# A change to a kernel

A Trainium2 kernel in raw Bass. Each change is traced through the code before it is run; then its result is given, and at the end why.

## The inputs

From the reference program:

~~~python
D_MODEL = 1024
BATCH = 1
SEQ = 512
DEPTH = 1
CHUNK = 64
N_MEM = 256
EPS = 1e-6
ROPE_THETA = 10000.0
NEG = -1e30
A_HEADS = 4
A_DK = 64
A_DV = 2 * A_DK
A_QK_W = A_HEADS * 2 * A_DK
A_WIDTH = A_HEADS * A_DV
Q_BLOCK = 128
B_HEADS = 8
B_DH = 64
B_WIDTH = B_HEADS * B_DH
B_LEFT_CHUNKS = 8
B_MAX_REL = 256
X_HEADS = 4
X_DH = D_MODEL // X_HEADS
D_FF = -(-(8 * D_MODEL) // (3 * 256)) * 256
OFF_QA = 0
OFF_KA = OFF_QA + A_QK_W
OFF_VA = OFF_KA + A_QK_W
OFF_QB = OFF_VA + A_WIDTH
OFF_KB = OFF_QB + B_WIDTH
OFF_VB = OFF_KB + B_WIDTH
OFF_GA = OFF_VB + B_WIDTH
OFF_GB = OFF_GA + D_MODEL
IN_COLS = OFF_GB + D_MODEL
GRID_W = 64
CTX_LEN = 256
D_HYENA = 512
D_GLA = D_MODEL - D_HYENA
GLA_HEADS = 4
GLA_DK = D_GLA // 2
GLA_DV = D_GLA
GLA_HEAD_DK = GLA_DK // GLA_HEADS
GLA_HEAD_DV = GLA_DV // GLA_HEADS
GATE_RANK = 16
GATE_NORMALIZER = 16.0
GLA_CHUNK = 64
SHORT_CONV = 3
FILTER_EMB = 33
FILTER_BANDS = (FILTER_EMB - 1) // 2
FILTER_HIDDEN = 64
FAST_DECAY_PCT = 0.3
def setup_inputs(seed=0):
    out = dict(first_inputs(seed))
    for name, value in second_inputs(seed + 1).items():
        if name != "x":
            out[name + "_2"] = value
    return out
def setup_inputs(seed=0):
    import zlib
    import numpy as np
    out = dict(_drawn_inputs(seed))
    spreads = {}
    factors = {'lam_k1': 3.595,
     'lam_q2': 3.807,
     'rel_bias': 8.0,
     'norm_cross_g': 8.0,
     'norm_mem_g': 6.595,
     'ctx_2': 3.68,
     'c_ctx_2': 4.791,
     'conv_b_2': 3.777,
     'gk_b_fwd_2': 8.0,
     'gk_w_bwd_2': 3.787,
     'gk_b_bwd_2': 8.0,
     'gla_norm_2': 8.0,
     'norm_ffn_g': 5.65,
     'norm_mlp_2': 3.799}
    for name, (base, spread) in spreads.items():
        noise = np.random.default_rng([zlib.crc32(name.encode()), seed]).standard_normal(out[name].shape)
        drawn = base * np.exp(spread * noise) if base else spread * noise
        out[name] = __import__('jax').numpy.asarray(drawn.astype(out[name].dtype))
    for name, factor in factors.items():
        out[name] = (out[name] * factor).astype(out[name].dtype)
    return out
~~~

## The kernel

This version passes the check below. Parts that the changes do not touch are left out, as marked.

~~~python
import collections
from contextlib import ExitStack
import concourse.bass as bass
import numpy as np
from concourse import mybir
ALU = mybir.AluOpType
ACT = mybir.ActivationFunctionType
AX = mybir.AxisListType
F32 = mybir.dt.float32
F32R = mybir.dt.float32r
P = 128
D = 1024
DT = D // P
S = 512
ST = S // P
MEM = 256
EPS = 1e-6
NEG = -1e30
CHUNK = 64
NCH = S // CHUNK
A_HEADS, A_DK = 4, 64
B_HEADS, B_DH = 8, 64
X_HEADS = 4
# ... lines 24 to 26 left out
LAM_INIT = 0.8 - 0.6
MAX_REL = 256
REL = 2 * MAX_REL + 1
# ... lines 30 to 46 left out
SLOTS = 3
SLAB_KT = 8
VEC_ROWS = [("norm_mix_g", 8), ("norm_cross_g", 8), ("norm_mem_g", 8), ("norm_ffn_g", 8),
# ... lines 50 to 53 left out
VEC_AT, _at = {}, 0
for _name, _n in VEC_ROWS:
    VEC_AT[_name] = _at
    _at += _n
VECS = _at
VEC_SPLIT = VEC_AT["b_ada_2"]
# ... lines 60 to 65 left out
        self.slot, self.turn = u % SLOTS, u // SLOTS
# ... lines 67 to 69 left out
        self.eng, self.sem, self.n = eng, sem, 0
# ... lines 71 to 75 left out
    def step(self, ins):
        self.mark(ins)
        self.settle()
def build(nc, t, out):
    ctx = ExitStack()
    with ctx:
        top = [16896]
        def place(name, shape, dt=F32, at=None):
            size = int(np.prod(shape[1:])) * 4
            if at is None:
                at = top[0]
                top[0] += (size + 31) // 32 * 32
            assert at + size <= 229344, (name, at + size)
            return nc.alloc_sbuf_tensor_at(name, shape, dt, offset=at)
        def sem(name):
            return ctx.enter_context(nc.semaphore(name))
        raw = [place(f"raw{i}", [P, SLAB_KT, P]) for i in range(SLOTS)]
        WH = [place(f"WH{i}", [P, SLAB_KT, P], F32R) for i in range(SLOTS)]
        WL = [place(f"WL{i}", [P, SLAB_KT, P], F32R) for i in range(SLOTS)]
        x_at = top[0]
        x = place("x", [P, DT, S])
        h_at = top[0]
        hH = place("hH", [P, DT, S], F32R)
        hL = place("hL", [P, DT, S], F32R)
        r_at = top[0]
        r = place("r", [P, S])
        acc = place("acc", [P, S])
        tmp = [place(f"tmp{i}", [P, S]) for i in range(4)]
# ... lines 104 to 110 stand in the diff
        mod = place("mod", [P, 48, 2])
        gain = place("gain", [P, 4, DT])
        lam_s = place("lam_s", [P, 8])
        tiny = place("tiny", [P, 16])
        warm = place("warm", [P, 1])
        tok_r = place("tok_r", [P, 12])
        head_r4 = place("head_r4", [P, G_HEADS, ST])
        nrm = place("nrm", [P, HT])
        gate_w = place("gate_w", [2 * RANK, 2, 256])
        Z = (top[0] + 511) // 512 * 512
        def z(name, kb, shape, dt=F32):
            return place(name, shape, dt, at=Z + int(kb * 1024))
        def hz(name, kb, shape, dt=F32):
# ... lines 124 to 131 left out
        tok = z("tok", 48, [P, ST, D])
        rope = z("rope", 64, [P, 2, S])
        vecload = z("vecload", 68, [P, 2, P])
        lam_parts = z("lam_parts", 70, [P, 4, A_DK])
# ... lines 136 to 142 stand in the diff
        attB = [z(f"attB{i}", kb, [P, ST, S]) for i, kb in enumerate((8, 32))]
        pB = [z(f"pB{i}", 96 + 2 * i, [P, S]) for i in range(4)]
        yaH = z("yaH", 80, [P, 4, S], F32R)
# ... lines 146 to 160 left out
        oH = z("oH", 0, [P, DT, S], F32R)
        oL = z("oL", 16, [P, DT, S], F32R)
# ... lines 163 to 231 left out
        ps = ctx.enter_context(nc.psum_tensor("ps", [P, 8, S], F32))
        def bank(i, n=S, m=P):
            return ps[0:m, i, 0:n]
        mod_dram = nc.dram_tensor("mod_rows_dram", (4, 6 * D), F32, kind="Internal")
        x_dram = nc.dram_tensor("x_kept_dram", (P, DT, S), F32, kind="Internal")
        bias_dram = nc.dram_tensor("bias_ext", (B_HEADS, 768), F32, kind="Internal")
# ... lines 238 to 303 left out
        at = {(un.stage.name, un.i): un for un in U_}
        outs, in_bank, made = 0, {}, collections.Counter()
        for un in U_:
# ... lines 307 to 312 left out
        def first_u(name):
            return at[name, 0].u
# ... lines 315 to 317 left out
        slab_in = [sem(f"slab_in{i}") for i in range(SLOTS)]
        high_done = sem("high_done")
        low_done = sem("low_done")
        unit_done = sem("unit_done")
        bank_free = sem("bank_free")
        res = {n: sem("res_" + n) for n in
               ("up", "out", "co", "gu", "dn2", "wo", "m1", "m2_3")}
        tok_in, const_in, vec_in, tables_in, rel_in = (
            sem(n) for n in ("tok_in", "const_in", "vec_in", "tables_in", "rel_in"))
        vec_t, vec_ok, x_t, x_sq, x_c, x_acc, stat_sum, stat_v, stat_r = (
# ... lines 328 to 335 stand in the diff
            sem(n) for n in ("cond_ok", "mod_in", "mod_mm", "lam_exp", "lam_ok"))
        row_out = [sem(f"row_out{i}") for i in range(2)]
        scored, maxed, exped, normed, turned, kept, pv_done, pv_out = (
            {k: sem(f"{n}_{k}") for k in ("ab", "c")} for n in
            ("scored", "maxed", "exped", "normed", "turned", "kept", "pv_done", "pv_out"))
        out_a, out_b = sem("out_a"), sem("out_b")
        head_sq, head_mm, head_v, head_r = (sem(n) for n in ("head_sq", "head_mm", "head_v", "head_r"))
        y_ok, silu_done, mem_in, own_v, own_a, mod_ok = (
            sem(n) for n in ("y_ok", "silu_done", "mem_in", "own_v", "own_a", "mod_ok"))
        ctx_in, gla_in, filt_in = (sem(n) for n in ("ctx_in", "gla_in", "filt_in"))
        og_h, yc_ok, yc_h = (sem(n) for n in ("og_h", "yc_ok", "yc_h"))
        h_ok, y_high, head_n = sem("h_ok"), sem("y_high"), sem("head_n")
        mix_high, mem_high, sum_ok, mg_high, o_high, prod_ok, f_high, m_high = (
            sem(n) for n in ("mix_high", "mem_high", "sum_ok", "mg_high", "o_high", "prod_ok", "f_high", "m_high"))
        res_high = {n: sem("high_" + n) for n in ("out", "co")}
        res_sq = {n: sem("square_" + n) for n in ("out", "co", "dn2", "wo", "m2_3")}
        md_t, md_h, md_ok = (sem(n) for n in ("md_t", "md_h", "md_ok"))
        g_mm, g_y, g_ln, g_cum, g_ex, g_arg, g_qk, g_done = (
            sem("gla_" + n) for n in ("mm", "y", "ln", "cum", "ex", "arg", "qk", "done"))
        kend_mm, kend_kept, state_mm, state_ok, fb_mm, att_ok, o_mm, o_sq = (
            sem(n) for n in ("kend_mm", "kend_kept", "state_mm", "state_ok", "fb_mm", "att_ok", "o_mm", "o_sq"))
        gh_v, gh_r, gh_scaled, gh_turned, gh_y = (sem("gla_head_" + n) for n in ("v", "r", "scaled", "turned", "y"))
        f_mm, f_arg, f_sin, f_out = (sem("filt_" + n) for n in ("mm", "arg", "sin", "out"))
        ab_done, ab_sq, ab_h, ab_l, nsum_ok, nrm_mm, nrm_v, nrm_r = (
            sem(n) for n in ("ab_done", "ab_sq", "ab_h", "ab_l", "nsum_ok", "nrm_mm", "nrm_v", "nrm_r"))
# ... lines 361 to 369 left out
        def vcol(name, i=0):
            c = VEC_AT[name]
            return vec[:, c + i:c + i + 1]
# ... lines 373 to 389 left out
        O_STEP, HEAD_STEP, TURN_STEP = (14, 15, 17, 19), (16, 17, 19, 21), (17, 17, 18, 18)
        PAIR_STEP = [1 + FILL.index((at["uu", HT + k], None)) for k in range(HT)]
        def ended_at(s_):
# ... lines 393 to 416 stand in the diff
                        sp.wait_ge(low_done, un.u - (SLOTS - 1))
# ... lines 418 to 424 stand in the diff
            load(first_u("gate"), at["up", 3].u)
            sp.wait_ge(unit_done, first_u("up"))
            sp.dma_start(memtok[:], t["mem"][0].rearrange("(t p) d -> p t d", p=P)).then_inc(mem_in, 16)
            load(at["up", 3].u, at["cq", 3].u)
            sp.wait_ge(bank_free, first_out("cq"))
            sp.dma_start(ctxtok[:], t["ctx_2"][0].rearrange("(t p) d -> p t d", p=P)).then_inc(ctx_in, 16)
            load(at["cq", 3].u, first_u("kp"))
            sp.wait_ge(md_ok, 2 * DT)
            sp.dma_start(masks[:], t["k_square"][3:5].rearrange("k p c -> p k c")).then_inc(gla_in, 16)
            sp.dma_start(reset[:], t["k_reset"]).then_inc(gla_in, 16)
            load(first_u("kp"), len(U_))
            for tt in (2, 0, 3, 1):
                if tt < 2:
                    sp.wait_ge(fin_dve, tt + 1)
                else:
                    sp.wait_ge(fin_act, tt - 1)
                sp.dma_start(out[0][tt * P:(tt + 1) * P, :], final[:, tt, :]).then_inc(fin_out, 16)
            sp.wait_ge(fin_out, 64)
        @block.gpsimd
# ... lines 444 to 463 stand in the diff
                un = U_[u]
                act.wait_ge(slab_in[un.slot], un.turn * 16 + 16)
                if u >= SLOTS:
                    act.wait_ge(unit_done, u - SLOTS + 1)
                s_, n = un.stage, width(un.stage)
                act.activation(WH[un.slot][:, 0:s_.kt, 0:n], raw[un.slot][:, 0:s_.kt, 0:n],
                               ACT.Copy).then_inc(high_done, 1)
            def follow(name, after=None, lo=0):
                for i in range(lo, st[name].n):
                    high(at[name, i].u + SLOTS)
                    if after:
                        after(at[name, i])
# ... lines 476 to 488 stand in the diff
                root_table()
                act.wait_ge(stat_v, stat_no[name] + 1)
                act.activation(dst[:, 0:n], tmp[3][:, 0:n], ACT.Sqrt).then_inc(stat_r, 1)
            def squared(un, g=None, second=None):
# ... lines 493 to 495 left out
                    act.wait_ge(res[name], i - 1)
                act.activation(tmp[i % 2][:], x[:, i, :], ACT.Square).then_inc(res_sq[name], 1)
                if second:
# ... lines 499 to 519 stand in the diff
                    act.activation(dst[:, 0:tt, i * P:(i + 1) * P],
                                   bank(5 + (n0 + i) % 2, tt * P).rearrange("p (t c) -> p t c", c=P),
                                   ACT.Copy).then_inc(v_kept, 1)
                return one
            def values(name, dst, n0, tt=ST):
                one = keep_v(dst, n0, tt)
                for i in range(st[name].n):
                    high(at[name, i].u + SLOTS)
# ... lines 528 to 532 left out
            def exp_ab(g):
                kind, n = item(g)
                nk, k = (n % ST + 1) * P, 2 * (n % 4)
                act.wait_ge(maxed["ab"], g + 1)
                if kind == "a":
                    if n >= 4:
                        act.wait_ge(turned["ab"], g - 3)
                    for c in range(2):
                        ins = act.activation(pA[n % 4][:, c, 0:nk], bank(3 + 2 * (n % 2) + c, nk), ACT.Exp,
                                             bias=tiny[:, k + c:k + c + 1], scale=A_DK ** -0.5,
                                             accum_out=tiny[:, 8 + k + c:9 + k + c])
# ... lines 544 to 547 left out
            def keep_ab(m):
# ... lines 549 to 555 left out
                dst = (attA if kind == "a" else attB)[h % 2]
# ... lines 557 to 604 left out
            def exp_c(n):
# ... lines 606 to 609 left out
                act.activation(pC[n % 4][:], bank(3 + n % 3, MEM), ACT.Exp, bias=tiny[:, k:k + 1], scale=1.0 / 16,
                               accum_out=tiny[:, 8 + k:9 + k]).then_inc(exped["c"], 1)
# ... lines 612 to 756 left out
            def conv_middle(un):
# ... lines 758 to 763 left out
                dst = x0c[:, tile, :] if tile < 4 else wk[:, tile - 4, :] if tile < 8 else tmp[2 + tile % 2][:]
# ... lines 765 to 849 left out
            act.wait_ge(stat_v, stat_no["fin2"] + 1)
            act.activation(tiny[:, 0:4], tiny[:, 0:4], ACT.Sqrt).then_inc(tok_rr, 1)
            act.wait_ge(tok_rr, 3)
            for tt in (2, 3):
                act.activation(final[:, tt, :], final[:, tt, :], ACT.Identity, scale=tiny[:, tt:tt + 1]).then_inc(fin_act, 1)
        @block.tensor
        def _(pe):
            def prep_tile(src, tiles, n0, k):
                if k >= 2:
                    pe.wait_ge(x_c, n0 + k - 1)
# ... lines 860 to 868 stand in the diff
            def token_sums(src, c0):
                for tt in range(ST):
                    ins = pe.matmul(ps[:, 7, c0 + tt:c0 + tt + 1], src[:, tt * P:(tt + 1) * P], ones[:, 0:1],
                                    start=True, stop=True, skip_group_check=True)
                ins.then_inc(stat_sum, 1)
            def spread(b, c0):
                for tt in range(ST):
                    ins = pe.matmul(ps[:, b, tt * P:(tt + 1) * P], tok_r[:, c0 + tt:c0 + tt + 1].to_broadcast([P, P]),
                                    ident[:], start=True, stop=True, skip_group_check=True)
                ins.then_inc(rr_mm, 1)
            def unit(un, rh, rl, n=S, m=P, extra=None):
                pe.wait_ge(high_done, un.u + 1)
# ... lines 881 to 913 left out
            def opening(name, rh, rl, order, ready, group):
                first = [at[name, j] for j in range(group)]
                for un in first:
                    begin(un)
                for c, (value, q) in enumerate(order):
                    if value:
                        pe.wait_ge(ready, value)
                    for un in first:
                        piece(un, rh, rl, [q], c, un.stage.kt)
# ... lines 923 to 925 left out
            def tiles(n0=0, n=DT):
                return [(n0 + k + 1, k) for k in range(n)]
# ... lines 928 to 930 left out
            def turn_final(k):
                pe.wait_ge(fin_h, k + 1)
                if k >= 2:
                    pe.wait_ge(fin_c, k - 1)
# ... lines 935 to 961 stand in the diff
                    if i >= 3:
                        pe.wait_ge(roped, i - 2)
                    pe.matmul(bank(3 + (i - 1) % 2), swap[:], tmp[(i - 1) % 2][:], start=True, stop=True).then_inc(rot_done, 1)
# ... lines 965 to 980 left out
            def score_ab(g):
                kind, n = item(g)
                h, qt = n // ST, n % ST
                nk = (qt + 1) * P
# ... lines 985 to 1001 left out
            def turn_ab(m):
# ... lines 1003 to 1006 left out
                src = pA[n % 4][:, 0, :] if kind == "a" else pB[n % 4][:]
# ... lines 1008 to 1010 left out
            def weigh_ab(head):
                pe.wait_ge(kept["ab"], ST * (head + 1))
                if head < A_HEADS:
# ... lines 1014 to 1016 left out
                    v, c, rows, src = vA, slice(h * P, (h + 1) * P), slice(0, P), attA[h % 2]
                else:
# ... lines 1019 to 1021 left out
                    elif h % 2 == 0:
                        pe.wait_ge(out_b, h // 2)
                    v, c, rows, src = vB, slice(h * B_DH, (h + 1) * B_DH), slice(64 * (h % 2), 64 * (h % 2) + 64), attB[h % 2]
                for b in range(ST):
                    ins = pe.matmul(ps[rows, 2, b * P:S], v[:, b, c], src[:, b, b * P:S],
# ... lines 1027 to 1033 stand in the diff
                    pe.wait_ge(v_kept, 8)
                if g == A_ITEMS:
                    pe.wait_ge(bank_free, at["qkb", 7].out + 1)
                if g < AB:
                    score_ab(g)
                if g in HEAD_STEPS:
                    h = HEAD_STEPS.index(g)
# ... lines 1041 to 1054 left out
            for i in range(2 * DT):
                yh, yl = (ybH, ybL) if i % 2 else (yaH, yaL)
                if i == 0:
                    opening("up", yh, yl, tiles(0, 4), y_ok, 1)
                    continue
                if i == 1:
                    pe.wait_ge(y_ok, DT)
                    pe.wait_ge(mem_in, 16)
                unit(at["up", i], yh, yl)
# ... lines 1064 to 1070 stand in the diff
            stat("cross", res["out"], DT)
            units("mk", memH, memL, MEM, 3)
            values("mv", memH, memL, 8, MEM)
            def score_c(n):
                h, q = n // ST, slice(n % ST * P, (n % ST + 1) * P)
                if n >= 3:
                    pe.wait_ge(exped["c"], n - 2)
# ... lines 1078 to 1082 left out
                ins.then_inc(scored["c"], 1)
            def turn_c(m):
                pe.wait_ge(normed["c"], m + 1)
                if m:
                    pe.wait_ge(kept["c"], m)
                for b in range(2):
                    ins = pe.transpose(ps[:, 7, b * P:(b + 1) * P], pC[m % 4][:, b * P:(b + 1) * P], ident[:])
                ins.then_inc(turned["c"], 1)
            def weigh_c(h):
                pe.wait_ge(kept["c"], ST * (h + 1))
                if h:
                    pe.wait_ge(pv_out["c"], 2 * h)
                for j, b_ in enumerate((2, 6)):
                    c = slice((2 * h + j) * P, (2 * h + j + 1) * P)
                    for b in range(2):
                        ins = pe.matmul(bank(b_), vc[:, b, c], pcT[h % 2][:, b, :], start=(b == 0), stop=(b == 1))
                ins.then_inc(pv_done["c"], 1)
            for i in range(3):
                unit(at["cq", i], hH, hL)
            pe.wait_ge(stat_v, stat_no["cross"] + 1)
            pe.wait_ge(v_kept, 16)
            co0, co1 = at["co", 0], at["co", 1]
            for s_ in range(C_ITEMS + 4):
                if s_ < C_ITEMS:
                    score_c(s_)
                un, part = cross_half(s_)
                if un:
                    half(un, part, hH, hL)
                if s_ == 10:
                    begin(co0)
                    pe.wait_ge(pv_out["c"], 2)
                    piece(co0, oH, oL, (0, 1), 0, DT)
                if s_ == 11:
                    begin(co1)
                    piece(co1, oH, oL, (0, 1), 0, DT)
                if s_ in (14, 16):
                    pe.wait_ge(pv_out["c"], 4)
                    piece(co0 if s_ == 14 else co1, oH, oL, (2, 3), 2, DT)
                if 0 <= s_ - 2 < C_ITEMS:
                    turn_c(s_ - 2)
                m = s_ - 2
                if m >= ST and m % ST == 1:
                    weigh_c(m // ST - 1)
                if s_ == 18:
                    for un in (co0, co1):
                        pe.wait_ge(pv_out["c"], 6)
                        piece(un, oH, oL, (4, 5), 4, DT)
            pe.wait_ge(pv_out["c"], 2 * X_HEADS)
            pe.wait_ge(ctx_in, 16)
            for i in range(DT):
                un = at["co", i]
                if i < 2:
                    piece(un, oH, oL, (6, 7), 6, DT)
# ... lines 1136 to 1142 stand in the diff
                pe.wait_ge(low_done, un.u + 1)
                if i % 4 == 0 and i:
                    pe.wait_ge(row_kept, i // 4)
                for q in range(2):
                    for w in (WH, WL):
                        k = 2 * (i % 4) + q
                        ins = pe.matmul(bank(5, S, 4), cR[:, k, :], wide(w[un.slot])[:, q, :],
                                        start=(k == 0 and w is WH), stop=(k == DT - 1 and w is WL))
                ins.then_inc(unit_done, 1)
# ... lines 1152 to 1375 left out
            for tt in range(ST):
                ins = pe.matmul(ps[:, 7, tt:tt + 1], acc[:, tt * P:(tt + 1) * P], ones[:, 0:1], start=True, stop=True,
                                skip_group_check=True)
            ins.then_inc(stat_sum, 1)
        @block.vector
        def _(dve):
# ... lines 1382 to 1387 left out
            def stat(name, n=S, sum_bank=7):
                dve.wait_ge(stat_sum, stat_no[name] + 1)
                own.step(dve.tensor_scalar(tmp[3][:, 0:n], bank(sum_bank, n), 1.0 / D, EPS, ALU.mult, ALU.add))
                dve.reciprocal(tmp[3][:, 0:n], tmp[3][:, 0:n]).then_inc(stat_v, 1)
            def low(src, g, dh, dl):
# ... lines 1393 to 1431 stand in the diff
                    dve.wait_ge(unit_done, un.u + 1)
                    dve.tensor_tensor(tmp[i % 2][:], bank(un.bank), r[:], ALU.mult).then_inc(bank_free, 1)
                    taken(un)
                if i >= 1:
                    k = i - 1
                    dve.wait_ge(rot_done, k + 1)
                    own.mark(dve.tensor_tensor(tmp[2][:], bank(3 + k % 2), rope[:, 1, :], ALU.mult))
# ... lines 1439 to 1444 stand in the diff
                    dve.tensor_tensor(dst(un.i), bank(un.bank, n), rr[:, 0:n], ALU.mult).then_inc(bank_free, 1)
                return one
            def values(name, c0, rr=r, n=S):
                for i in range(st[name].n):
                    un = at[name, i]
                    dve.wait_ge(unit_done, un.u + 1)
# ... lines 1451 to 1454 left out
            dve.wait_ge(silu_c, 2)
            own.step(dve.tensor_scalar(cR[:, :, 0:2], cS[:], 1.0, None, ALU.mult))
            dve.tensor_tensor(cR[:, :, 2:4], cS[:], cR[:, :, 0:2].bitcast(F32), ALU.subtract).then_inc(cond_ok, 1)
# ... lines 1458 to 1461 left out
            def evict_ab(g):
                un, part = half_at(g)
                if part:
# ... lines 1465 to 1467 left out
                    if un.i == 0:
                        dve.wait_ge(pv_done["ab"], 3)
                    if un.i == 4:
                        dve.wait_ge(pv_done["ab"], 4)
                    gate_tile(un)
            def max_ab(g):
                kind, n = item(g)
                h, qt = n // ST, n % ST
                nk, k = (qt + 1) * P, 2 * (n % 4)
                dve.wait_ge(scored["ab"], g + 1)
                if kind == "a":
                    both = ps[:, 3 + 2 * (n % 2):5 + 2 * (n % 2), 0:nk]
                    own.step(dve.memset(both[0:CHUNK, :, nk - CHUNK:nk], NEG))
                    own.step(dve.tensor_reduce(tiny[:, k:k + 2], both, AX.X, ALU.max))
                    dve.tensor_scalar(tiny[:, k:k + 2], tiny[:, k:k + 2], -(A_DK ** -0.5), None, ALU.mult).then_inc(maxed["ab"], 1)
                else:
# ... lines 1484 to 1490 stand in the diff
            def norm_ab(g):
                kind, n = item(g)
                nk, k = (n % ST + 1) * P, 2 * (n % 4)
                dve.wait_ge(exped["ab"], g + 1)
                if kind == "a":
                    p1, p2 = pA[n % 4][:, 0, 0:nk], pA[n % 4][:, 1, 0:nk]
                    own.step(dve.reciprocal(tiny[:, 8 + k:10 + k], tiny[:, 8 + k:10 + k]))
                    own.step(dve.tensor_scalar(p2, p2, tiny[:, 9 + k:10 + k], lam_s[:, 7:8], ALU.mult, ALU.mult))
                    dve.scalar_tensor_tensor(p1, p1, tiny[:, 8 + k:9 + k], p2, ALU.mult, ALU.add).then_inc(normed["ab"], 1)
                else:
                    own.step(dve.reciprocal(tiny[:, 8 + k:9 + k], tiny[:, 8 + k:9 + k]))
                    p = pB[n % 4][:, 0:nk]
                    dve.tensor_scalar(p, p, tiny[:, 8 + k:9 + k], None, ALU.mult).then_inc(normed["ab"], 1)
            def keep_out(head):
                if head < A_HEADS:
                    dve.wait_ge(pv_done["ab"], head + 1)
# ... lines 1507 to 1512 left out
            def y_low(k):
                src, yh, yl = (qA, yaH, yaL) if k < 4 else (qB, ybH, ybL)
# ... lines 1515 to 1517 left out
            for g in range(STEPS):
# ... lines 1519 to 1528 left out
                if g in HEAD_STEPS:
# ... lines 1530 to 1532 left out
                    dve.reciprocal(tmp[h][:], tmp[h][:]).then_inc(head_v, 1)
                if 39 <= g < 43:
                    h = g - 39
                    dve.wait_ge(head_r, h + 1)
                    dve.scalar_tensor_tensor(qA[:, h, :], qA[:, h, :], vcol("subln_g"), tmp[h][:], ALU.mult, ALU.mult).then_inc(head_n, 1)
            dve.wait_ge(turned["ab"], AB)
# ... lines 1539 to 1545 left out
            def memory_tile(k):
                m = mem_t[k % 2][:]
                dve.wait_ge(x_sq, 8 + k + 1)
# ... lines 1549 to 1555 stand in the diff
                    un = at["up", 2 * k + j]
                    dve.wait_ge(unit_done, un.u + 1)
                    dve.wait_ge(sig_done, 2 * k + j + 1)
# ... lines 1559 to 1566 left out
                rest(both, mgH[:, k, :], mgL[:, k, :]).then_inc(res["up"], 1)
# ... lines 1568 to 1597 left out
            stat("mem", MEM, 6)
            dve.wait_ge(stat_r, 2)
            residual("out", g="norm_cross_g", done="out")
# ... lines 1601 to 1607 stand in the diff
            each("mk", one, 3)
            values("mv", 8, rm, MEM)
            dve.wait_ge(stat_r, stat_no["cross"] + 1)
            query_tile = times_r(lambda i: qc[:, i, :])
            def max_c(n):
                k = 2 * (n % 4)
                dve.wait_ge(scored["c"], n + 1)
                own.step(dve.tensor_reduce(tiny[:, k:k + 1], bank(3 + n % 3, MEM), AX.X, ALU.max))
                dve.tensor_scalar(tiny[:, k:k + 1], tiny[:, k:k + 1], -1.0 / 16, None, ALU.mult).then_inc(maxed["c"], 1)
            def norm_c(n):
                k, p = 2 * (n % 4), pC[n % 4][:]
                dve.wait_ge(exped["c"], n + 1)
                own.step(dve.reciprocal(tiny[:, 8 + k:9 + k], tiny[:, 8 + k:9 + k]))
                dve.tensor_scalar(p, p, tiny[:, 8 + k:9 + k], None, ALU.mult).then_inc(normed["c"], 1)
            def out_c(h):
                dve.wait_ge(pv_done["c"], h + 1)
                dve.wait_ge(o_high, h + 1)
                for j, b_ in enumerate((2, 6)):
                    c = 2 * h + j
                    rest(bank(b_), oH[:, c, :], oL[:, c, :]).then_inc(pv_out["c"], 1)
                dve.wait_ge(pv_out["c"], 2 * h + 2)
            each("cq", query_tile, 0, 3)
            for s_ in range(C_ITEMS + 1):
                if s_ < C_ITEMS:
                    max_c(s_)
                un, part = cross_half(s_ - 1) if s_ else (None, 0)
# ... lines 1634 to 1643 left out
            dve.wait_ge(stat_r, stat_no["ctx"] + 1)
            stat("ffn")
            dve.wait_ge(stat_r, stat_no["ffn"] + 1)
# ... lines 1647 to 1826 left out
            def conv(un):
                tile, b3 = un.i, bank(un.bank).rearrange("p (r c) -> p r c", c=CHUNK)
                dst = x0c[:, tile, :] if tile < 4 else wk[:, tile - 4, :] if tile < 8 else tmp[2 + tile % 2][:]
# ... lines 1830 to 1996 left out
    tt, ff = np.arange(S), np.arange(S)
# ... lines 1998 to 2040 left out
    for i, (shape, dtype) in enumerate(_OUTS):
# ... lines 2042 to 2047 left out
~~~

## The check

Each version is built for the chip and then run in the instruction-level simulator with its race detector on. The run must end, and the outputs must be finite and agree with the reference within bounds. A version can fail by a data race, a semaphore race, a deadlock, NaN or inf, wrong values, a read of memory that it has not written, or a refusal by the build. The simulator fills memory that was never written with NaN and refuses most reads of bytes that still belong to an earlier tile.

## Change 1, to the kernel above

~~~diff
--- before.py
+++ after.py
@@ -104,7 +104,6 @@
         ident = place("ident", [P, P])
         ones = place("ones", [P, P])
         swap = place("swap", [P, P])
-        anti = place("anti", [P, P])
         vec = place("vec", [P, VECS])
         cS = place("cS", [P, DT, 2])
         cR = place("cR", [P, DT, 4], F32R)
@@ -136,7 +135,6 @@
         bias_t = z("bias_t", 80, [P, B_HEADS, S])
         rows = [z(f"rows{i}", kb, [4, S]) for i, kb in enumerate((93, 89))]
         mod_rows = hz("mod_rows", 0, [48, 4, P])
-        hankel = z("hankel", 0, [P, B_HEADS, S])
         rel_ext = z("rel_ext", 16, [B_HEADS, 768])
         attA = [z(f"attA{i}", 48 + 8 * i, [P, ST, S]) for i in range(2)]
         pA = [z(f"pA{i}", 64 + 4 * i, [P, 2, S]) for i in range(4)]
@@ -328,8 +326,8 @@
             sem(n) for n in ("vec_t", "vec_ok", "x_t", "x_sq", "x_c", "x_acc", "stat_sum",
                              "stat_v", "stat_r"))
         row_kept = sem("row_kept")
-        silu_c, rel_ok, rel_out, rel_back, rel_mm, bias_ok = (
-            sem(n) for n in ("silu_c", "rel_ok", "rel_out", "rel_back", "rel_mm", "bias_ok"))
+        silu_c, rel_ok, rel_out, rel_back, r_ok, bias_ok = (
+            sem(n) for n in ("silu_c", "rel_ok", "rel_out", "rel_back", "r_ok", "bias_ok"))
         rot_done, roped, v_turned, v_kept, sig_done = (
             sem(n) for n in ("rot_done", "roped", "v_turned", "v_kept", "sig_done"))
         cond_ok, mod_in, mod_mm, lam_exp, lam_ok = (
@@ -393,24 +391,13 @@
             un, part = FILL[s_ - 1] if 0 < s_ <= len(FILL) else (None, 0)
             return un if part != 0 else None
         block = ctx.enter_context(nc.Block())
-        CONSTS_IN = 16 * 2 + 2
+        CONSTS_IN = 16 + 2
         @block.sync
         def _(sp):
             sp.dma_start(ident[:], t["k_square"][0]).then_inc(tok_in, 16)
-            sp.dma_start(tok[:], t["x"][0].rearrange("(t p) d -> p t d", p=P)).then_inc(tok_in, 16)
-            for k, dst in enumerate((swap, anti)):
-                sp.dma_start(dst[:], t["k_square"][1 + k]).then_inc(const_in, 16)
-            sp.dma_start(rel_ext[:, 0:REL], t["rel_bias"][0]).then_inc(rel_in, 16)
-            for name, n in VEC_ROWS:
-                c = VEC_AT[name]
-                side, c = (0, c) if c < VEC_SPLIT else (1, c - VEC_SPLIT)
-                src = t[name]
-                while len(src.shape) > 1:
-                    src = src.rearrange("a b -> (a b)") if len(src.shape) == 2 else src.rearrange("a b c -> (a b c)")
-                sp.dma_start(vecload[c:c + n, side, :], src.rearrange("(n p) -> n p", p=P)).then_inc(vec_in, 16)
-            sp.dma_start(rope[:], t["k_rope"].rearrange("a p s -> p a s")).then_inc(tables_in, 16)
-            for k, name in enumerate(("lam_q1", "lam_k1", "lam_q2", "lam_k2")):
-                sp.dma_start(lam_parts[:, k, :], t[name][0].partition_broadcast(P)).then_inc(tables_in, 16)
+            for e in range(2):
+                some = slice(e * D // 2, (e + 1) * D // 2)
+                sp.dma_start(tok[:, :, some], t["x"][0].rearrange("(t p) d -> p t d", p=P)[:, :, some]).then_inc(tok_in, 16)
             def load(lo, hi):
                 for un in U_[lo:hi]:
                     if un.u >= SLOTS:
@@ -418,7 +405,13 @@
                     s_ = un.stage
                     dst = wide(raw[un.slot]) if s_.name == "ada" else raw[un.slot][:, 0:s_.kt, 0:width(s_)]
                     sp.dma_start(dst, s_.source(un.i)).then_inc(slab_in[un.slot], 16)
-            load(0, first_u("gate"))
+            load(0, SLOTS)
+            sp.dma_start(rel_ext[:, 0:REL], t["rel_bias"][0]).then_inc(rel_in, 16)
+            sp.dma_start(swap[:], t["k_square"][1]).then_inc(const_in, 16)
+            sp.dma_start(rope[:], t["k_rope"].rearrange("a p s -> p a s")).then_inc(tables_in, 16)
+            for k, name in enumerate(("lam_q1", "lam_k1", "lam_q2", "lam_k2")):
+                sp.dma_start(lam_parts[:, k, :], t[name][0].partition_broadcast(P)).then_inc(tables_in, 16)
+            load(SLOTS, first_u("gate"))
             sp.wait_ge(const_in, CONSTS_IN)
             for d, name in enumerate(("gk_w_fwd_2", "gk_w_bwd_2")):
                 sp.dma_start(gate_w[d * RANK:(d + 1) * RANK, d, :], t[name][0]).then_inc(gla_in, 16)
@@ -444,20 +437,27 @@
         def _(pool):
             pool.memset(ones[:], 1.0).then_inc(const_in, 1)
             pool.memset(gate_w[:], 0.0).then_inc(const_in, 1)
-            pool.wait_ge(rel_ok, 1)
-            pool.dma_start(bias_dram[:, :], rel_ext[:]).then_inc(rel_out, 16)
-            pool.wait_ge(rel_out, 16)
-            pool.dma_start(hankel[:], bass.AP(bias_dram, MAX_REL - P + 1, [[1, P], [768, B_HEADS], [1, S]])).then_inc(rel_back, 16)
             for un in U_:
                 s_, n = un.stage, width(un.stage)
                 pool.wait_ge(high_done, un.u + 1)
                 pool.tensor_tensor(WL[un.slot][:, 0:s_.kt, 0:n], raw[un.slot][:, 0:s_.kt, 0:n],
                                    WH[un.slot][:, 0:s_.kt, 0:n].bitcast(F32),
                                    ALU.subtract).then_inc(low_done, 1)
+                if un.u == SLOTS - 1:
+                    pool.wait_ge(rel_ok, 1)
+                    pool.dma_start(bias_dram[:, :], rel_ext[:]).then_inc(rel_out, 16)
+                    pool.wait_ge(rel_out, 16)
+                    pool.dma_start(bias_t[:], bass.AP(bias_dram, MAX_REL - P + 1, [[1, P], [768, B_HEADS], [1, S]])).then_inc(rel_back, 16)
         @block.scalar
         def _(act):
             own = Own(act, own_a)
-            act.wait_ge(const_in, CONSTS_IN)
+            for name, n in VEC_ROWS:
+                c = VEC_AT[name]
+                side, c = (0, c) if c < VEC_SPLIT else (1, c - VEC_SPLIT)
+                src = t[name]
+                while len(src.shape) > 1:
+                    src = src.rearrange("a b -> (a b)") if len(src.shape) == 2 else src.rearrange("a b c -> (a b c)")
+                act.dma_start(vecload[c:c + n, side, :], src.rearrange("(n p) -> n p", p=P)).then_inc(vec_in, 16)
             def high(u):
                 if u >= len(U_):
                     return
@@ -476,13 +476,10 @@
             def prep_tile(n, n0, k, dst, squares):
                 act.wait_ge(x_t, n0 + k + 1)
                 if k >= 2:
-                    act.wait_ge(x_acc, n0 + k - 1)
+                    act.wait_ge(x_acc, n0 - DT + k - 1)
                 act.activation(dst, bank(3 + k % 2, n), ACT.Copy).then_inc(x_c, 1)
                 act.wait_ge(x_c, n0 + k + 1)
                 act.activation(squares[k % 2][:, 0:n], dst, ACT.Square).then_inc(x_sq, 1)
-            def prep(tiles, n0, keep):
-                for k in range(DT):
-                    prep_tile(tiles * P, n0, k, keep[:, k, :], tmp[2:4])
             def root_table():
                 own.step(act.activation(warm[:], ones[:, 0:1], ACT.Sqrt))
             def stat(name, dst, n=S):
@@ -499,21 +496,33 @@
                     act.activation(tmp[2 + i % 2][:], x[:, i, :], ACT.Square, scale=vcol(second, i)).then_inc(res_sq[name], 1)
                 if g:
                     act.activation(hH[:, i, :], x[:, i, :], ACT.Identity, scale=vcol(g, i)).then_inc(res_high[name], 1)
-            prep(ST, 0, x)
+            def tok_square(e, tt):
+                act.activation(tmp[2 * e][:], tok[:, tt, e * S:(e + 1) * S], ACT.Square,
+                               accum_out=tok_r[:, 4 * e + tt:4 * e + tt + 1]).then_inc(x_sq, 1)
+                act.wait_ge(x_sq, ST * e + tt + 1)
+            act.wait_ge(tok_in, 32)
+            for tt in range(ST):
+                tok_square(0, tt)
             act.wait_ge(vec_ok, 1)
             for k in range(DT):
-                act.activation(hH[:, k, :], x[:, k, :], ACT.Identity, scale=vcol("norm_mix_g", k)).then_inc(mix_high, 1)
-            stat("x", r)
-            for u in range(SLOTS):
-                high(u)
-            for h in range(B_HEADS):
-                act.wait_ge(rel_mm, h + 1)
-                act.activation(bias_t[:, h, :], bank(5 + h % 2), ACT.Copy, scale=float(B_DH) ** 0.5).then_inc(bias_ok, 1)
+                act.wait_ge(x_t, k + 1)
+                act.activation(hH[:, k, :], bank(3 + k % 4), ACT.Identity, scale=vcol("norm_mix_g", k)).then_inc(mix_high, 1)
+                if k in (1, 2, 4):
+                    high((1, 2, 4).index(k))
+            act.wait_ge(tok_in, 48)
+            for tt in range(ST):
+                tok_square(1, tt)
+            act.wait_ge(const_in, CONSTS_IN)
+            root_table()
+            act.wait_ge(stat_v, 1)
+            act.activation(tok_r[:, 0:4], tok_r[:, 0:4], ACT.Sqrt).then_inc(stat_r, 1)
+            act.wait_ge(stat_sum, 1)
+            act.activation(r[:], bank(7), ACT.Copy).then_inc(r_ok, 1)
+            follow("rope")
             act.activation(cS[:, :, 0], vec[:, VEC_AT["c_2"]:VEC_AT["c_2"] + DT], ACT.Silu).then_inc(silu_c, 1)
             act.activation(cS[:, :, 1], vec[:, VEC_AT["c_ctx_2"]:VEC_AT["c_ctx_2"] + DT], ACT.Silu).then_inc(silu_c, 1)
             act.wait_ge(lam_ok, 2)
             act.activation(lam_s[:, 2:4], lam_s[:, 0:2], ACT.Exp).then_inc(lam_exp, 1)
-            follow("rope")
             def keep_v(dst, n0, tt=ST):
                 def one(i):
                     act.wait_ge(v_turned, n0 + i + 1)
@@ -860,9 +869,6 @@
                 for i in range(tiles):
                     ins = pe.transpose(ps[:, 3 + k % 2, i * P:(i + 1) * P], src[:, i, k * P:(k + 1) * P], ident[:])
                 ins.then_inc(x_t, 1)
-            def prep(src, tiles, n0):
-                for k in range(DT):
-                    prep_tile(src, tiles, n0, k)
             def stat(name, ready, value, n=S):
                 pe.wait_ge(ready, value)
                 pe.matmul(bank(7, n), ones[:], acc[:, 0:n], start=True, stop=True).then_inc(stat_sum, 1)
@@ -935,27 +941,52 @@
                 for i in range(ST):
                     ins = pe.transpose(ps[:, 3 + k % 2, i * P:(i + 1) * P], tmp[2 + k % 2][:, i * P:(i + 1) * P], ident[:])
                 ins.then_inc(fin_t, 1)
+            def token_tile(k):
+                if k >= 4:
+                    pe.wait_ge(x_c, k - 3)
+                for i in range(ST):
+                    ins = pe.transpose(ps[:, 3 + k % 4, i * P:(i + 1) * P], tok[:, i, k * P:(k + 1) * P], ident[:])
+                ins.then_inc(x_t, 1)
+            def start_high(j, c):
+                un = at["rope", j]
+                if c == 0:
+                    pe.wait_ge(high_done, un.u + 1)
+                for e, a in enumerate((hH, hL)):
+                    pe.matmul(bank(un.bank), WH[un.slot][:, c, :], a[:, c, :], start=(c == 0 and e == 0), stop=False)
+            def start_low(j):
+                un = at["rope", j]
+                pe.wait_ge(low_done, un.u + 1)
+                for c in range(DT):
+                    ins = pe.matmul(bank(un.bank), WL[un.slot][:, c, :], hH[:, c, :], start=False, stop=(c == DT - 1))
+                ins.then_inc(unit_done, 1)
             pe.wait_ge(tok_in, 32)
-            prep(tok, ST, 0)
-            pe.wait_ge(const_in, CONSTS_IN)
+            for k in range(4):
+                token_tile(k)
             pe.wait_ge(vec_in, 16 * len(VEC_ROWS))
             pe.transpose(ps[:, 0, 0:VEC_SPLIT], vecload[0:VEC_SPLIT, 0, :], ident[0:VEC_SPLIT, 0:VEC_SPLIT])
             n = VECS - VEC_SPLIT
             pe.transpose(ps[:, 1, 0:n], vecload[0:n, 1, :], ident[0:n, 0:n]).then_inc(vec_t, 1)
-            stat("x", x_acc, DT)
-            pe.wait_ge(rel_back, 16)
-            for h in range(B_HEADS):
-                if h >= 2:
-                    pe.wait_ge(bias_ok, h - 1)
-                for b in range(ST):
-                    d = ST - 1 - b
-                    ins = pe.matmul(ps[:, 5 + h % 2, b * P:(b + 1) * P], hankel[:, h, d * P:(d + 1) * P],
-                                    anti[:], start=(b == 0), stop=True, skip_group_check=True)
-                ins.then_inc(rel_mm, 1)
+            pe.wait_ge(tok_in, 48)
+            for c in range(DT + 2):
+                if c < DT:
+                    pe.wait_ge(h_ok, c + 1)
+                    start_high(0, c)
+                    start_high(1, c)
+                if c >= 2:
+                    start_high(2, c - 2)
+                if c < 4:
+                    token_tile(4 + c)
+            start_low(0)
+            pe.wait_ge(stat_r, 1)
+            for tt in range(ST):
+                ins = pe.matmul(ps[:, 7, tt * P:(tt + 1) * P], tok_r[:, tt:tt + 1].to_broadcast([P, P]), ident[:],
+                                start=True, stop=True, skip_group_check=True)
+            ins.then_inc(stat_sum, 1)
+            start_low(1)
+            start_low(2)
+            pe.wait_ge(const_in, CONSTS_IN)
             for i in range(9):
-                if i == 0:
-                    opening("rope", hH, hL, tiles(), h_ok, 2)
-                elif 1 < i < 8:
+                if 2 < i < 8:
                     unit(at["rope", i], hH, hL)
                 if i >= 1:
                     pe.wait_ge(bank_free, i)
@@ -1027,7 +1058,7 @@
                                     start=(b == 0), stop=True, skip_group_check=True)
                 ins.then_inc(pv_done["ab"], 1)
             pe.wait_ge(roped, 8)
-            pe.wait_ge(bias_ok, B_HEADS + 1)
+            pe.wait_ge(bias_ok, 1)
             pe.wait_ge(bank_free, first_out("qkb"))
             for g in range(STEPS):
                 if g == 1:
@@ -1064,7 +1095,7 @@
                 if i % 2:
                     prep_tile(memtok, 2, 8, i // 2)
             opening("out", mgH, mgL, tiles(), res["up"], 1)
-            pe.wait_ge(x_acc, 2 * DT)
+            pe.wait_ge(x_acc, DT)
             pe.matmul(bank(6, MEM), ones[:], mem_acc[:], start=True, stop=True).then_inc(stat_sum, 1)
             units("out", mgH, mgL, S, 1)
             units("mk", memH, memL, MEM, 0, 3)
@@ -1136,7 +1167,7 @@
                 else:
                     unit(un, oH, oL)
                 prep_tile(ctxtok, 2, 16, i)
-            pe.wait_ge(x_acc, 3 * DT)
+            pe.wait_ge(x_acc, 2 * DT)
             pe.matmul(bank(6, MEM), ones[:], ctx_acc[:], start=True, stop=True).then_inc(stat_sum, 1)
             def ada(i):
                 un = at["ada", i]
@@ -1393,39 +1424,30 @@
                 return dve.scalar_tensor_tensor(dl, src, g, dh.bitcast(F32), ALU.mult, ALU.subtract)
             def rest(src, dh, dl):
                 return dve.tensor_tensor(dl, src, dh.bitcast(F32), ALU.subtract)
-            def prep(tiles, n0):
-                n = tiles * P
-                own.step(dve.memset(acc[:], 0.0))
-                for k in range(DT):
-                    dve.wait_ge(x_sq, n0 + k + 1)
-                    dve.tensor_tensor(acc[:, 0:n], acc[:, 0:n], tmp[2 + k % 2][:, 0:n], ALU.add).then_inc(x_acc, 1)
-                    dve.wait_ge(x_acc, n0 + k + 1)
             def keep_final(k):
                 dve.wait_ge(fin_t, k + 1)
                 dve.tensor_copy(final[:, :, k * P:(k + 1) * P], bank(3 + k % 2).rearrange("p (t c) -> p t c", c=P)).then_inc(fin_c, 1)
-            dve.wait_ge(rel_in, 16)
-            dve.tensor_copy(rel_ext[:, REL:768], rel_ext[:, REL - 1:REL].to_broadcast([B_HEADS, 768 - REL])).then_inc(rel_ok, 1)
-            prep(ST, 0)
             dve.wait_ge(vec_t, 1)
             own.step(dve.tensor_copy(vec[:, 0:VEC_SPLIT], ps[:, 0, 0:VEC_SPLIT]))
             own.step(dve.tensor_copy(vec[:, VEC_SPLIT:VECS], ps[:, 1, 0:VECS - VEC_SPLIT]))
             dve.tensor_scalar(vcol("subln_g"), vcol("subln_g"), 1.0 - LAM_INIT, None, ALU.mult).then_inc(vec_ok, 1)
             dve.wait_ge(vec_ok, 1)
-            stat("x")
             for k in range(DT):
                 dve.wait_ge(mix_high, k + 1)
-                low(x[:, k, :], vcol("norm_mix_g", k), hH[:, k, :], hL[:, k, :]).then_inc(h_ok, 1)
-            dve.wait_ge(h_ok, DT)
+                low(bank(3 + k % 4), vcol("norm_mix_g", k), hH[:, k, :], hL[:, k, :]).then_inc(h_ok, 1)
+                dve.tensor_copy(x[:, k, :], bank(3 + k % 4)).then_inc(x_c, 1)
+            dve.wait_ge(x_sq, 2 * ST)
+            own.step(dve.tensor_tensor(tok_r[:, 0:4], tok_r[:, 0:4], tok_r[:, 4:8], ALU.add))
+            own.step(dve.tensor_scalar(tok_r[:, 0:4], tok_r[:, 0:4], 1.0 / D, EPS, ALU.mult, ALU.add))
+            dve.reciprocal(tok_r[:, 0:4], tok_r[:, 0:4]).then_inc(stat_v, 1)
+            dve.wait_ge(rel_in, 16)
+            own.step(dve.tensor_scalar(rel_ext[:, 0:REL], rel_ext[:, 0:REL], float(B_DH) ** 0.5, None, ALU.mult))
+            dve.tensor_copy(rel_ext[:, REL:768], rel_ext[:, REL - 1:REL].to_broadcast([B_HEADS, 768 - REL])).then_inc(rel_ok, 1)
             dve.wait_ge(tables_in, 80)
             for c in range(2):
                 own.step(dve.tensor_tensor(lam_parts[:, 2 * c, :], lam_parts[:, 2 * c, :], lam_parts[:, 2 * c + 1, :], ALU.mult))
                 dve.reduce_sum(lam_s[:, c:c + 1], lam_parts[:, 2 * c, :], AX.X).then_inc(lam_ok, 1)
-            dve.wait_ge(lam_exp, 1)
-            own.step(dve.tensor_tensor(lam_s[:, 6:7], lam_s[:, 3:4], lam_s[:, 2:3], ALU.subtract))
-            own.step(dve.tensor_scalar(lam_s[:, 7:8], lam_s[:, 6:7], -LAM_INIT, None, ALU.add))
-            dve.wait_ge(bias_ok, B_HEADS)
-            dve.memset(bias_t[0:CHUNK, :, S - CHUNK:S], NEG * float(B_DH) ** 0.5).then_inc(bias_ok, 1)
-            dve.wait_ge(stat_r, 1)
+            dve.wait_ge(r_ok, 1)
             for i in range(9):
                 if i < 8:
                     un = at["rope", i]
@@ -1439,6 +1461,11 @@
                     own.step(dve.tensor_tensor(tmp[3][:], tmp[k % 2][:], rope[:, 0, :], ALU.mult))
                     dve.tensor_tensor((qA if k < 4 else kA)[:, k % 4, :], tmp[2][:], tmp[3][:], ALU.add).then_inc(roped, 1)
                     dve.wait_ge(roped, k + 1)
+            dve.wait_ge(lam_exp, 1)
+            own.step(dve.tensor_tensor(lam_s[:, 6:7], lam_s[:, 3:4], lam_s[:, 2:3], ALU.subtract))
+            own.step(dve.tensor_scalar(lam_s[:, 7:8], lam_s[:, 6:7], -LAM_INIT, None, ALU.add))
+            dve.wait_ge(rel_back, 16)
+            dve.memset(bias_t[0:CHUNK, :, 0:CHUNK], NEG * float(B_DH) ** 0.5).then_inc(bias_ok, 1)
             def times_r(dst, rr=r, n=S):
                 def one(un):
                     dve.wait_ge(unit_done, un.u + 1)
@@ -1484,7 +1511,7 @@
                     if n >= 4:
                         dve.wait_ge(turned["ab"], g - 3)
                     own.step(dve.tensor_tensor_reduce(
-                        out=pB[n % 4][:, 0:nk], in0=bank(3 + n % 3, nk), in1=bias_t[:, h, S - nk:S],
+                        out=pB[n % 4][:, 0:nk], in0=bank(3 + n % 3, nk), in1=bias_t[:, h, 0:nk][:, ::-1],
                         scale=float(B_DH) ** -0.5, scalar=-3.0e38, op0=ALU.add, op1=ALU.max,
                         accum_out=tiny[:, k:k + 1]))
                     dve.tensor_scalar(tiny[:, k:k + 1], tiny[:, k:k + 1], -1.0, None, ALU.mult).then_inc(maxed["ab"], 1)
@@ -1549,7 +1576,7 @@
                 dve.wait_ge(mem_high, k + 1)
                 own.mark(low(m, vcol("norm_mem_g", k), memH[:, k, :], memL[:, k, :]))
                 dve.tensor_tensor(mem_acc[:], mem_acc[:], mem_sq[k % 2][:], ALU.add).then_inc(x_acc, 1)
-                dve.wait_ge(x_acc, 8 + k + 1)
+                dve.wait_ge(x_acc, k + 1)
             own.step(dve.memset(mem_acc[:], 0.0))
             for k in range(DT):
                 for j in range(2):
@@ -1601,7 +1628,7 @@
             def context_tile(k):
                 dve.wait_ge(x_sq, 16 + k + 1)
                 dve.tensor_tensor(ctx_acc[:], ctx_acc[:], ctx_sq[k % 2][:], ALU.add).then_inc(x_acc, 1)
-                dve.wait_ge(x_acc, 16 + k + 1)
+                dve.wait_ge(x_acc, DT + k + 1)
             one = times_r(lambda i: kc[:, i, :], rm, MEM)
             each("mk", one, 0, 3)
             stat("cross")
~~~

### Trace

**1. The hunks in order.**
- SBUF: `anti` (512 B) and `hankel` (Z+0 to Z+16 KiB) go.
- Semaphores: `rel_mm` becomes `r_ok`, and `CONSTS_IN` goes from 34 to 18.
- SP queue: `tok` arrives as two DMAs on `tok_in`. The `VEC_ROWS` loads move to ACT. `rel_ext`, `swap`, `rope` and `lam_parts` follow slabs 0 to 2.
- Pool: the `bias_dram` round trip moves after unit 2 and lands in `bias_t`.
- ACT: `prep` is replaced by `tok_square`, `hH` comes from banks 3 to 6, `tok_r` gets a Sqrt and `r` is copied from bank 7. `x_acc` waits shift by 8.
- PE: `token_tile`, `start_high`, `start_low`, and a `tok_r` broadcast into bank 7. `bias_ok` is waited at 1.
- DVE: `prep` goes, `hL` and `x` come from PSUM, new statistics on `tok_r`, `rel_ext` is scaled, `lam` and the mask come after the rope loop, and `in1` is reversed.

**2. Bias indices.** The DMA gives `bias_t[p,h,j] = ext[129+p+j]`, with maximum 129+127+511 = 767, the last column of 768. With `bias_t[:, h, 0:nk][:, ::-1]`, key j reads ext[129+p+nk-1-j]. For nk = 128(qt+1) that is ext[256 + (128·qt+p) - j], the value the removed `anti` product gave for its block. The mask must cover the last 64 keys for rows 0 to 63. Reversed, those are columns 0 to 63, and `bias_t[0:CHUNK, :, 0:CHUNK]` is exactly that. The factor 8 moves from the ACT copy to `rel_ext`, and the tail copy follows that scaling through `own.step`. The values agree.

**3. Bias ordering.** DVE increments `rel_ok`; Pool waits for it, writes `bias_dram`, waits `rel_out` 16, then reads it back. DVE waits `rel_back` 16 before its memset increments `bias_ok`. PE waits `bias_ok` 1 before scoring, so DVE's later read follows. What else occupies `rel_ext`'s bytes at Z+16 KiB stands in omitted lines.

**4. Can the opening loop deadlock?** Tiles 0 to 3 need no `x_c`, so `x_t` reaches 4. ACT issues `high(0)` after k=1 and `high(1)` after k=2. PE at c=0 needs `h_ok` 1 and `high_done` 2, then token 4 waits `x_c` 1, which DVE gives at k=0. ACT at k=4 needs `x_t` 5, which token 4 supplies, and then issues `high(2)`. PE at c=2 needs `high_done` 3. At c=3 token 7 needs `x_c` 4, given at DVE k=3. `start_low(0)` needs Pool's `low_done` 1. Pool blocks on `rel_ok` only after `low_done` 3. DVE reaches `rel_ok` after `x_sq` 8 and needs nothing from Pool. No cycle appears.

**5. PSUM banks.** Bank 3 is read by ACT, then, after `mix_high`, by DVE's `low` and `tensor_copy`. PE rewrites it after `x_c`, carried by the second of those in-order reads. Banks 0 and 1 hold the vector transposes until DVE's copies settle before `vec_ok`. The first `start_high` needs `h_ok` 1, which is later. Bank 7 is written by four matmuls, and ACT copies it after `stat_sum` 1. DVE's rope work waits `r_ok`. The assignment of `un.bank` for rope unit 2 is left out, so its separation from units 0 and 1 cannot be confirmed.

**6. Recounting the shared semaphores.** `x_sq` still gets 8 at the start (4+4), `x_t` 8 and `x_c` 8, now from DVE. `x_acc` loses 8: ACT at n0=8, k=2 waits 1, DVE waits k+1, PE waits 8 and later 16. The context tile waits 8+k+1. These fit one another. `const_in` totals 16+1+1 = 18, and every printed wait is for the whole total. `stat_v`, `stat_r` and `stat_sum` each still gain one.

**7. `tmp` and `tok_r`.** `tok_square` uses `tmp[0]` and `tmp[2]` as dumps. DVE's first rope write to `tmp[0]` follows `r_ok`, hence follows every square. `tok_r[:, 0:8]` is written by `accum_out`, and DVE waits `x_sq` 8. ACT's Sqrt waits `stat_v`, and PE waits `stat_r`. This chain is closed.

**8. `tok_in`.** SP now issues three DMAs, all incrementing one semaphore, with no wait between them:
`sp.dma_start(ident[:], ...).then_inc(tok_in, 16)` and, for e = 0 and 1, `sp.dma_start(tok[:, :, some], ...).then_inc(tok_in, 16)`.
The total is 48. Before the change there were two, and the printed wait of 32 was the total. Now both PE (`pe.wait_ge(tok_in, 32)`) and ACT (`act.wait_ge(tok_in, 32)`) wait for an intermediate value and then read. PE transposes `tok[:, i, k*P:(k+1)*P]` for k = 0 to 3 through `ident`; ACT squares `tok[:, tt, 0:512]`.

Does 32 mean that `ident` and half 0 have landed? The Trainium skill's DMA page ("DMA: Bandwidth & Descriptors") says that a transfer runs on up to 16 engines that finish independently, each posting its own +1, and that completion is not FIFO per issuing engine. All three transfers span 128 partitions, so k = 16. A value of 32 can be 16 from `ident`, 12 from half 0 and 4 from half 1. Then four engines' share of half 0 may still be in flight. The same page warns of this arrangement: two DMAs in flight on one semaphore can meet a wait before the earlier one has landed.

Could issue order close it? All three are on SP's queue, but that page gives no such order across the 16 engines. No SP wait stands between them. The later `wait_ge(tok_in, 48)` is sound but comes after the early reads. Nothing closes this one.

**9. The other multi-DMA semaphores.** `vec_in` is waited at `16 * len(VEC_ROWS)` and `tables_in` at 80 (one `rope` and four `lam`): full totals. `rel_in`, `rel_out` and `rel_back` carry one DMA each. `slab_in` is per slot, and its reload waits on the earlier use through `low_done`. Only `tok_in` gained an intermediate wait.

**10. Operand legality.** The SBUF `in1` with step -1 stays inside a 512-element row. `tok_r[:, tt:tt+1].to_broadcast` as stationary has the form already in `spread`. DVE takes one PSUM tensor per instruction in `low(bank(...), ...)`, the other input being `hH` in SBUF. All are acceptable.

**11. Weighing.** Arithmetic, banks and cycles hold as far as printed. The fault is step 8: the wait for 32 on `tok_in` can be met by different sets of increments, because half 1's share the count with `ident` and half 0. It sits at the first wait of PE and ACT and exists on every schedule as an ambiguous wait. The stale read of `tok` or `ident` is its possible consequence and ranks below it. The rope unit's bank is an unseen, lesser risk. The forecast is that the detector will report a semaphore race on `tok_in`.

Verdict before the run: it fails with a semaphore race (chance of passing: 13 in 100).

### Result

The version failed with a semaphore race.

~~~text
SemaphoreRace: PE (I-3837) waits for semaphore $115 tok_in >= 32, which can be met by SP (I-244) (incremented it to 16), SP (I-245) (incremented it to 32) and also by SP (I-245) (incremented it to 32), SP (I-246) (incremented it to 48): on hardware the wait may pass after either.
~~~

## Trying a fix

Step 8 found it: PE's wait, `tok_in >= 32`, is met by I-244 with I-245 (`ident`, half 0), or by I-245 with I-246 (half 1). Half 1's increment must follow those counted; an SP wait supplies this for PE and ACT without another semaphore.

~~~diff
--- before.py
+++ after.py
@@ -397,4 +397,6 @@
             sp.dma_start(ident[:], t["k_square"][0]).then_inc(tok_in, 16)
             for e in range(2):
+                if e:
+                    sp.wait_ge(tok_in, 32)
                 some = slice(e * D // 2, (e + 1) * D // 2)
                 sp.dma_start(tok[:, :, some], t["x"][0].rearrange("(t p) d -> p t d", p=P)[:, :, some]).then_inc(tok_in, 16)
~~~

Only `ident` and half 0 can now bring `tok_in` to 32. Half 1 is issued after that, and 48 remains the full total. SP's new wait depends only on its two issued DMAs, so it adds no cycle, space or count. The remaining risk is a second fault hidden by this one: the bank of rope unit 2, the moved completion counts of `x_c`, or a left-out user of `acc` that relied on the removed memset. A pass is more likely than not. Chance of passing: 77 in 100.

The patched version passed the check.

The run confirms that the added wait closes the ambiguity at PE and ACT; it was not made on a chip. It is a real cure, but orders more than needed: half 1 and everything SP queues behind it, slabs 0 to 2 included, now wait for `ident` and half 0, so that overlap is given up. "Half 1's increment must follow those counted" is too strong: following the waits, or a semaphore of its own, would also do.

## Why change 1 failed

The deciding rule has two arms: an increment that a wait did not count is safe when ordered after the wait, or after the increments that it counted. Half 1 had neither. In the original kernel 32 was the full count of two DMAs. Results on a chip could be wrong, since the skill's DMA page reports stale data observed on trn2 from this pattern; whether this kernel would read stale bytes is not run.

The trace in hindsight. The forecast before the run was right, and step 8 decided it; its split 16 + 12 + 4 does sum to 32. One sentence of step 3 is false: it leaves whatever else occupies `rel_ext`'s bytes to omitted lines, but `oL = z("oL", 16, [P, DT, S], F32R)` is printed and starts at the same Z+16 KiB. The printed writes of `oL`, in DVE's `out_c`, come after DVE's wait on `rel_back`, so no fault follows. Recounted: `CONSTS_IN` 16 + 2 = 18; bias maximum 129 + 127 + 511 = 767; `x_sq` 4 + 4 = 8. The message names PE's wait alone; the ACT wait has the same shape. The patched version adds only SP's wait and leaves the bias path, the opening loop and the `x_acc` recount as they were, so its passing run supports steps 2, 4 and 6. It also supports what steps 3 and 5 left to omitted lines, `rel_ext`'s neighbours and the bank of rope unit 2, for the simulator only. That the left-out users of `acc` do without the removed memset rests on that run too, not on printed lines.

To carry over. When several DMAs share a semaphore, compare each wait with the sum of all increments that may be in flight. A wait below that sum does not say which DMA landed, even when one queue issued them in order, unless each increment it does not count is ordered after the wait or after the increments it counts.
